# A change to a kernel

A Trainium2 kernel in raw Bass. Each change is traced through the code before it is run; then its result is given, and at the end why.

## The inputs

From the reference program:

~~~python
D_MODEL = 1024
BATCH = 1
SEQ = 256
DEPTH = 2
DEC_BATCH = 8
DEC_SEQ = 1
PAST_LEN = 256
PAGE_SIZE = 128
D_POOL = D_MODEL // 2
POOL_WINDOWS = (2, 4, 8, 16)
POOL_GROUP = D_POOL // len(POOL_WINDOWS)
POOL_HIST = max(POOL_WINDOWS) - 1
D_CONV = D_MODEL // 2
CONV_WIDTH = 3
HEAD_DIM = 64
N_HEADS = D_MODEL // HEAD_DIM
N_KV = 4
GROUP = N_HEADS // N_KV
D_ATTN = N_HEADS * HEAD_DIM
D_KV = N_KV * HEAD_DIM
ROT_DIM = HEAD_DIM // 4
ROPE_THETA = 500000.0
CMP_LEN = 32
CMP_STRIDE = 16
SEL_LEN = 64
N_SEL = 8
WINDOW = 512
Q_BLOCK = 64
FORCE_SCORE = 1.0e4
LN_EPS = 1e-5
ALPHA = (2 * DEPTH) ** 0.25
BETA = (8 * DEPTH) ** -0.25
IN_SIZES = (D_POOL, D_POOL,
            D_CONV, D_CONV, D_CONV, D_CONV,
            D_ATTN, D_KV, D_KV, D_KV, D_KV, D_KV, D_KV, 3 * N_HEADS, D_ATTN,
            3 * D_MODEL)
D_IN = sum(IN_SIZES)
kernel_name = 'nsa_pool_conv_gated_hybrid_step'
~~~

The reference program's inputs, by name, type and shape:

~~~text
x_prompt: float32 [1, 256, 1024]
x_sample: float32 [8, 1, 1024]
cache_k_cmp: float32 [2, 20, 128, 4, 64]
cache_v_cmp: float32 [2, 20, 128, 4, 64]
cache_k_sel: float32 [2, 20, 128, 4, 64]
cache_v_sel: float32 [2, 20, 128, 4, 64]
page_table: int32 [8, 2]
state_k_win: float32 [2, 8, 256, 4, 64]
state_v_win: float32 [2, 8, 256, 4, 64]
state_pool: float32 [2, 8, 15, 512]
state_conv: float32 [2, 8, 2, 512]
w_in: float32 [2, 1024, 9776]
pool_w: float32 [2, 4, 128, 128]
pool_scale: float32 [2, 512]
conv_w: float32 [2, 3, 512]
cmp_pe: float32 [2, 2, 32, 64]
cmp_w: float32 [2, 2, 2048, 64]
proj_a: float32 [2, 512, 1024]
proj_b: float32 [2, 512, 1024]
proj_c: float32 [2, 1024, 1024]
w_out: float32 [2, 1024, 1024]
ln_g: float32 [2, 1024]
ln_b: float32 [2, 1024]
~~~

## The kernel

This version passes the check below. Parts that the changes do not touch are left out, as marked.

~~~python
from contextlib import ExitStack
import numpy as np
import concourse.bass as bass
from concourse import mybir
F32 = mybir.dt.float32
F32R = mybir.dt.float32r
BF16 = mybir.dt.bfloat16
I32 = mybir.dt.int32
ALU = mybir.AluOpType
ACT = mybir.ActivationFunctionType
AX_X = mybir.AxisListType.X
P = 128
DEPTH = 2
D_MODEL = 1024
SEQ = 256
NB = 8
T = SEQ + NB
PAST = 256
KEYS = PAST + 1
HD = 64
HEADS = 16
PAIRS = HEADS // 2
GP = 2
R = 4
CT = 16
TAPS = 32
CMP_CACHED = NB * 2 * 4 * P // 2
CMP_OWN = 2 * 4 * SEQ // 2
NC = 15
KT8 = D_MODEL // P
ALPHA = (2 * DEPTH) ** 0.25
EPS = 1e-5
QK = HD ** -0.5
MASKED = -1.0e30
FLOOR = -1.0e29
WINDOWS = (2, 4, 8, 16)
HIST = 15
KC, VC, KS, KW, VS, VW, Q, NG = 0, 2, 4, 6, 8, 10, 12, 20
PU, CB, CC, CX, PZ, CZ, AZ = 21, 25, 29, 33, 37, 41, 45
KEPT = 53
LATE = 38
Y_A_HI, Y_B_HI, Y_C_HI, M_HI = VS, CZ, KC, AZ
LATE_PV = 46
ROPED = [KS, KS + 1, KW, KW + 1] + list(range(Q, Q + 8))
ROPE_PAIRS = [KS, KW] + list(range(Q, Q + 8, 2))
ROPE_AFTER = [8, 10, 16, 17, 19, 20]
RING = 5
WARM = 11
PRM = {}
# ... lines 50 to 53 left out
    _at += _n
N_PRM = _at
CST = {}
_at = 0
for _name, _n in (("rope_c", T), ("rope_s", T), ("cmp_c", CT), ("cmp_s", CT), ("ident", P), ("perm", P),
                  ("causal", P), ("cmp_mask", 2 * CT), ("own_row", NB), ("own_head", 4 * P),
                  ("inv_count", 4 * CT), ("gate_head", HEADS), ("gate_type", 3),
                  ("own_pick", GP * 2 * HD)):
    CST[_name] = (_at, _n)
    _at += _n
N_CST = _at
ST_PP, ST_PS, ST_CP, ST_CS, N_ST = 0, 60, 540, 548, 612
def make_order(l):
    order = []
    for n in range(21):
        order.append(("dense", n))
        if l and n in (2, 3):
            order.append(("pre_out", n - 2))
        if n in ROPE_AFTER:
            order.append(("rope", ROPE_AFTER.index(n)))
        if n in (9, 10):
            order.append(("cmp_swap", n - 9))
        if n == 13:
            order += [("v_rows", 0), ("v_rows", 1)]
        if n == 15:
            order.append(("v_new_in", 0))
        if n == 18:
            order.append(("v_new", 0))
    order += [("cmp_k", 0), ("gates", 0), ("cmp_v", 0), ("cmp_sum", 0), ("cmp_sum", 1), ("dense", 21),
              ("cmp_rope", 0), ("cmp_vrows", 0), ("dense", 22), ("cmp_scores", 0), ("dense", 23), ("cmp_soft", 0),
              ("dense", 24)]
    nxt = 25
    for p in range(PAIRS):
        order.append(("scores", p))
        if p == 0:
            order.append(("cmp_turn", 0))
        for g2 in range(2):
            u = 2 * p + g2
            if p > 0:
                order.append(("turn", u - 2))
            order.append(("exp", u))
            if g2:
                order.append(("scale", u - 1))
            order.append(("dense", nxt))
            nxt += 1
            if g2 and p > 0:
                order.append(("pv", p - 1))
            if g2:
                order.append(("scale", u))
            if u in POOL_AFTER:
                order.append(("pool", POOL_AFTER.index(u)))
    order += [("turn", HEADS - 2), ("one_cmp_scores", 0), ("one_scores", 0), ("dense", 41), ("turn", HEADS - 1),
              ("dense", 42), ("pv", PAIRS - 1), ("one_turn", 0), ("conv", 0), ("dense", 43), ("one_pv", 0), ("conv", 1),
              ("dense", 44), ("conv", 2), ("dense", 45), ("one_scores", 1), ("dense", 46), ("one_turn", 1),
              ("one_cmp_turn", 0), ("conv", 3), ("dense", 47), ("one_pv", 1), ("silu", 0), ("mix", 0),
              ("dense", 48), ("one_out", 0), ("silu", 1), ("mix", 1), ("dense", 49), ("conv", 4), ("mix", 2),
              ("dense", 50), ("y", 0), ("mix", 3), ("dense", 51), ("y_high", 0), ("y", 2),
              ("dense", 52), ("y_high", 1), ("y_rest", 0), ("y_high", 2)]
    for n in range(3 * GATE_RING):
        order.append(("gate", n))
        order += [[("y_rest", 1), ("y_rest", 2), ("y", 3)], [("y_high", 3)], [("y_rest", 3), ("y", 4)],
                  [("y_high", 4)], [("y_rest", 4), ("y", 5)], [("y_high", 5)], [("y_rest", 5)], [], []][n]
    for i in range(KT8):
        if i >= GATE_RING:
            order += [("gate", 3 * i + j) for j in range(3)]
        order.append(("merge", i))
    for i in range(KT8):
        order.append(("out", i))
        if i:
            order.append(("mean", i - 1))
    if l == DEPTH - 1:
        return order + [("mean", KT8 - 1), ("warm", 0), ("squares", 0), ("norm", 0)]
    order += [("pre_k", 0), ("mean", KT8 - 1), ("pre_k", 1), ("pre_k", 2), ("squares", 0)]
    order += [("pre_k", t) for t in range(3, KT8)] + [("pre_v", t) for t in range(KT8)]
    return order + [("norm", 0)]
POOL_AFTER = (1, 3, 4, 6, 7, 9, 10, 12)
GATE_RING = 3
Y_PARTS = [(CB, Y_B_HI, 4), (PU, Y_A_HI, 4)] + [(Q + 2 * n, Y_C_HI + 2 * n, 2) for n in range(4)]
ORDERS = [make_order(l) for l in range(DEPTH)]
STEPS = [(l, step, i) for l in range(DEPTH) for step, i in ORDERS[l]]
_silu = [s for s in ORDERS[0] if s[0] == "silu" or s[0] == "dense" and s[1] >= AZ]
SIGMOIDS, SIGMOIDS_BEFORE = len(_silu), {s: n + 1 for n, s in enumerate(_silu)}
SLOTS_OF_STEP = {"dense": 1, "cmp_k": 1, "cmp_v": 1, "gate": 1, "merge": 2, "out": 1, "pre_k": 1, "pre_v": 1}
COMPRESS = ("cmp_k", "cmp_v", "pre_k", "pre_v")
SLOT_OF, SLOTS, SPLIT_SLOTS = {}, 0, []
for _l, _step, _i in STEPS:
    if _step in SLOTS_OF_STEP and not (_step in ("pre_k", "pre_v") and _i):
        SLOT_OF[_l, _step, _i] = SLOTS
        if _step not in COMPRESS:
            SPLIT_SLOTS += range(SLOTS, SLOTS + SLOTS_OF_STEP[_step])
        SLOTS += SLOTS_OF_STEP[_step]
SPLIT_NO = {n: d for d, n in enumerate(SPLIT_SLOTS)}
SPLITS = len(SPLIT_SLOTS)
HI_RING = 3
D0, D1, SA, SB, PT0, PT1, OT, MI = range(8)
def banks_of(l, step, i):
    if step in ("pre_k", "pre_v"):
        return [] if i else [(PT0, PT1)[step == "pre_v"]]
    if l and step in ("cmp_k", "cmp_v"):
        return [(SB, PT0)[step == "cmp_v"]]
    if step == "dense":
        return [i % 2]
    if step == "gate":
        return [(KEPT + i) % 2]
    if step == "merge":
        return [SA, SB, PT0] if i % 2 == 0 else [PT1, OT, MI]
    if step == "out":
        return [(KEPT + 3 * KT8 + i) % 2]
# ... lines 162 to 179 left out
    return {"v_new": [SB], "cmp_k": [SA, SB], "gates": [MI],
            "cmp_v": [OT, PT0], "cmp_rope": [MI],
            "cmp_vrows": [SB], "cmp_scores": [SA], "cmp_turn": [PT0], "one_cmp_scores": [SB],
            "one_cmp_turn": [MI], "one_out": [MI]}.get(step, [])
def plan_fills():
    fill, total = {}, [0] * 8
    for l, step, i in STEPS:
        for j, b in enumerate(banks_of(l, step, i)):
            total[b] += 1
            fill[l, step, i, j] = (b, total[b])
    return fill
FILL = plan_fills()
BY_SLOT = set(SLOTS_OF_STEP)
def filled_count(l, step, i, j):
    bank, k = FILL[l, step, i, j]
    return bank, sum(1 for (_, s, _, _), (b, m) in FILL.items() if b == bank and m <= k and s not in BY_SLOT)
def plan_splits():
    split = {}
    for l, step, i in STEPS:
        if (l, step, i) in SLOT_OF and step not in COMPRESS:
            used = [SPLIT_NO[SLOT_OF[l, step, i] + j] for j in range(SLOTS_OF_STEP[step])]
            split[l, step, i] = [d + 2 for d in used if d + 2 < SPLITS]
    for l in range(DEPTH):
        for p in range(PAIRS):
            split[l, "scores", p] = split.pop((l, "dense", 25 + 2 * p))
        split[l, "norm", 0] = split[l, "out", KT8 - 1]
        split[l, "out", KT8 - 1], split[l, "out", KT8 - 2] = split[l, "out", KT8 - 2], []
    return split
SPLIT_AT = plan_splits()
SWAP_AFTER = {SLOT_OF[l, "dense", n + 1]: (l, n) for l in range(DEPTH) for n in [KC, VC] + ROPE_PAIRS}
PARAMS_AT = {SLOT_OF[l, "dense", RING]: l for l in range(DEPTH)}
ROPE_Z = [0, 2, 0, 2, 4, 6]
VECTOR_STEPS = 95
def trunk(nc, x_in, weights, params, consts, pages, kcmp, vcmp, ksel, vsel, kwin, vwin,
          y_out, kv_out, state_out, kwin_out, vwin_out):
    n_pool = kcmp.shape[1]
    with ExitStack() as ctx:
        def sb(name, shape, dt=F32):
            return ctx.enter_context(nc.sbuf_tensor(name, shape, dt))
        def sem(name):
            return ctx.enter_context(nc.semaphore(name))
        bank = [ctx.enter_context(nc.psum_tensor(f"bank{b}", [P, 512], F32)) for b in range(8)]
        def shared(name, shape, at, dt=F32R):
            return nc.alloc_sbuf_tensor_at(name, shape, dt, offset=at)
        x_hi = sb("x_hi", [P, KT8, T], F32R)
# ... lines 225 to 243 left out
        ones = sb("ones", [P, P])
        eps = sb("eps", [P, 1])
# ... lines 246 to 254 left out
        vc_one = sb("vc_one", [P, GP, P])
        bias = sb("bias", [P, 2])
        tmp = sb("tmp", [P, 3, 288])
        c_max = sb("c_max", [P, 32])
        c_sum = sb("c_sum", [P, 32])
# ... lines 260 to 264 left out
        p_cmp = sb("p_cmp", [P, CT])
        p_cmp_x = sb("p_cmp_x", [P, NB, CT])
        p_tail = sb("p_tail", [P, 2, NB])
        one_max = sb("one_max", [P, 3])
        one_sum = sb("one_sum", [P, 3])
        p_cmp_t = sb("p_cmp_t", [P, P])
        p_tail_t = sb("p_tail_t", [2 * NB, P])
        pu_one = sb("pu_one", [P, 4, NB, HIST + 1])
        pu_sum = sb("pu_sum", [P, 4, NB])
        hc_one = sb("hc_one", [P, 4, 3, NB])
        state = sb("state", [P, N_ST])
        rstd = sb("rstd", [P, T])
        NE = HIST + SEQ
        hf = h[:, LATE:KEPT, :].rearrange("p a t -> p (a t)")
        sum_a = hf[:, 0:4 * NE].rearrange("p (g t) -> p g t", g=4)
        sum_b = hf[:, 4 * NE:8 * NE].rearrange("p (g t) -> p g t", g=4)
        pc_t = hf[:, 8 * NE:8 * NE + GP * SEQ].rearrange("p (g t) -> p g t", g=GP)
        vc_at = 8 * NE + GP * SEQ
        vc_bd = hf[:, vc_at:vc_at + GP * R * P].rearrange("p (g r n) -> p g r n", g=GP, r=R)
        halves = hf[:, 0:2 * 10 * 4 * CT].rearrange("p (v s g c) -> p v s g c", v=2, s=10, g=4)
        zf = z[:, :, :].rearrange("p a t -> p (a t)")
        mf = m[:, :, :].rearrange("p a t -> p (a t)")
        q_pad = zf[:, 0:NB * GP * 32].rearrange("p (b g n) -> p b g n", b=NB, g=GP)
        pu_ext = mf[:, 0:4 * NE].rearrange("p (g t) -> p g t", g=4)
        hc_ext = mf[:, 0:4 * (2 + SEQ)].rearrange("p (g t) -> p g t", g=4)
# ... lines 290 to 301 left out
        def c(name):
            at, n = CST[name]
            return cst[:, at:at + n]
        def pr(name, i=0, n=None):
            at, size = PRM[name]
            return prm[:, at + i:at + i + (size if n is None else n)]
# ... lines 308 to 325 left out
        vector_step = sem("vector_step")
# ... lines 327 to 336 left out
        max_ready, probs_ready = sem("max_ready"), sem("probs_ready")
        early_odd = sem("early_odd_scores")
        q_pad_clear, q_pad_ready = sem("q_pad_clear"), sem("q_pad_ready")
        k_new_ready = sem("k_new_ready")
        one_max_ready, one_exped, one_probs = sem("one_max_ready"), sem("one_exped"), sem("one_probs")
        sel_v_used = sem("sel_v_used")
        sigmoids = sem("sigmoids")
        pooled, convolved = sem("pooled"), sem("convolved")
        y_ready = sem("y_ready")
        y_hi_ready, y_split = sem("y_hi_ready"), sem("y_split")
        m_hi_ready, m_split = sem("m_hi_ready"), sem("m_split")
        merged, squared, std_ready = sem("merged"), sem("squared"), sem("std_ready")
        mean_ready, squared_sum, centered = sem("mean_ready"), sem("squared_sum"), sem("centered")
        state_ready, state_staged = sem("state_ready"), sem("state_staged")
        pool_goes = sem("pool_goes")
        kv_stored, state_stored, win_copied, y_stored = (
            sem("kv_stored"), sem("state_stored"), sem("win_copied"), sem("y_stored"))
        block = ctx.enter_context(nc.Block())
        def wait_slot(eng, l, step, i, j=None):
            s = SLOT_OF[l, step, i] + (SLOTS_OF_STEP[step] - 1 if j is None else j)
            eng.wait_ge(slots_done, RING + s + 1)
        def wait_filled(eng, l, step, i, j=0):
            b, k = filled_count(l, step, i, j)
            eng.wait_ge(filled[b], k)
        def wait_emptied(eng, l, step, i, j=0):
            b, k = FILL[l, step, i, j]
            eng.wait_ge(emptied[b], k)
        @block.sync
        def _(sp):
            def load(row, i):
                return sp.dma_start(ring[:, i % RING, :, :], weights[row].rearrange("a p (k n) -> (a p) k n", k=KT8)
                                    ).then_inc(landed[i % RING], 16)
            def swap(l, first):
                for n in (first, first + 1):
                    wait_emptied(sp, l, "dense", n)
                if first in ROPE_PAIRS:
                    u = ROPE_PAIRS.index(first)
                    if u == 0:
                        sp.wait_ge(z_clear, 1)
                    if 2 <= u < 4:
                        sp.wait_ge(roped, l * len(ROPED) + 2 * (u - 1))
                    if u >= 4:
                        sp.wait_ge(cmp_in_ready, 2 * l + u - 3)
                    dst = ROPE_Z[u]
                    for at in (0, 8, HD, HD + 8):
                        to = at + 8 if at % HD == 0 else at - 8
                        sp.dma_start(z[to:to + 8, dst:dst + 2, :], h[at:at + 8, first:first + 2, :]
                                     ).then_inc(rope_landed[u], 16)
                else:
                    if first == KC:
                        sp.wait_ge(z_clear, 1)
                    dst = 4 if first == KC else 6
                    for at in (0, HD):
                        sp.dma_start(z[HD - at:2 * HD - at, dst:dst + 2, 0:SEQ], h[at:at + HD, first:first + 2, 0:SEQ]
                                     ).then_inc(own_landed[first // VC], 16)
            load(slice(0, 1), 0)
            for k in range(KT8 // 2):
                part = slice(2 * k, 2 * k + 2)
                sp.dma_start(m[:, part, :], x_in[:, part, :]).then_inc(x_loaded[k], 16)
            load(slice(1, 2), 1)
            for n in range(2, SLOTS):
                before = n - RING
                if before >= 0:
                    sp.wait_ge(slots_done, RING + before + 1)
                load(slice(n, n + 1), n)
                if before in SWAP_AFTER:
                    swap(*SWAP_AFTER[before])
                if n in PARAMS_AT:
                    l = PARAMS_AT[n]
                    sp.wait_ge(x_ready, (l + 1) * (KT8 // 2))
                    sp.dma_start(prm[:, :], params[l]).then_inc(params_loaded, 16)
            for k in range(KT8 // 2):
                part = slice(2 * k, 2 * k + 2)
                sp.wait_ge(output_ready, k + 1)
                sp.dma_start(y_out[:, part, :], m[:, part, :]).then_inc(y_stored, 16)
            sp.wait_ge(y_stored, KT8 // 2 * 16)
        @block.gpsimd
        def _(pool):
            pool.dma_start(page[:, :], pages).then_inc(pages_loaded, 16)
            pool.memset(ones[:, :], 1.0 / D_MODEL).then_inc(ones_ready, 1)
            pool.memset(eps[:, :], EPS)
            pool.memset(zf, 0.0).then_inc(z_clear, 1)
# ... lines 419 to 430 left out
            def load_pages(l, cache, dst_of, landed_sem):
                with pool.Fori(0, NB) as b:
                    for half in range(2):
                        pg = pool.value_load(page[0:1, bass.ds(b * 2 + half, 1)], min_val=0, max_val=n_pool - 1)
                        pool.dma_start(dst_of(b, half), cache[bass.ds(l, 1), bass.ds(pg, 1)].rearrange(
                            "a b p n -> (a b p) n" if len(cache.shape) == 4 else "a b p g n -> (a b p) g n")
                            ).then_inc(landed_sem, 16)
            def cmp_dst(view):
                return lambda b, half: view[:, bass.ds(b * 2 + half, 1), :].rearrange("p s t -> p (s t)")
            def go():
                pool.sem_inc(pool_goes, 1)
# ... lines 442 to 499 left out
        def _(pe):
            pe.sem_inc(slots_done, RING)
            def keep_warm(times, columns):
                for n in range(times):
                    pe.matmul(bank[OT][:, 0:columns], ones[:, :], c("rope_c")[:, 0:columns] if columns > P else ones[:, :],
                              start=True, stop=True)
            pe.wait_ge(ones_ready, 1)
            keep_warm(WARM, P)
            for l in range(DEPTH):
                def weight(i):
                    s = i % RING
                    pe.wait_ge(landed[s], (i // RING + 1) * 16)
                    return ring[:, s]
                def split_weight_at(i):
                    d = SPLIT_NO[i]
                    pe.wait_ge(w_lo_ready, d + 1)
                    return w_hi[:, d % HI_RING], w_lo[:, i % RING]
                def out_bank(step, i, j=0):
                    b, k = FILL[l, step, i, j]
                    if k > 1:
                        pe.wait_ge(emptied[b], k - 1)
                    return bank[b]
                def done(ins, step, i, j=0):
                    b, _ = FILL[l, step, i, j]
                    ins.then_inc(filled[b], 1)
                def product(out, w, rhs, k0=0, kn=KT8, ready=None):
                    w_high, w_rest = w
                    for k in range(kn):
                        if ready:
                            ready(k)
                        high, rest = rhs(k)
                        pe.matmul(out, w_high[:, k0 + k, :], high, start=(k == 0), stop=False)
                        pe.matmul(out, w_rest[:, k0 + k, :], high, start=False, stop=False)
                        ins = pe.matmul(out, w_high[:, k0 + k, :], rest, start=False, stop=(k == kn - 1))
                    return ins
                def own_scores(out, n, keys):
                    for q in range(2):
                        for gp in range(GP):
                            for b4 in range(4):
                                b = 4 * q + b4
                                ins = pe.matmul(out[32 * b4:32 * b4 + 32, 0:n], q_pad[:, b, gp, :], keys(b, gp),
                                                start=(q == 0 and gp == 0), stop=(q == 1 and gp == 1),
                                                skip_group_check=True)
                    return ins
                def cached_tap(out, w, which, tap):
                    return pe.matmul(out[:, 0:CMP_CACHED // KT8].rearrange("p (n m) -> p n m", m=32), w[:, tap, :],
                                     tap_view[which][:, tap], start=(tap == 0), stop=(tap == KT8 - 1))
                def x_tile(k):
                    return x_hi[:, k, :], x_lo[:, k, :]
                for step, i in ORDERS[l]:
# ... lines 550 to 627 left out
                    elif step == "cmp_sum":
# ... lines 629 to 631 left out
                        if l:
                            wait_emptied(pe, l - 1, "pre_v" if i else "pre_k", 0)
                        for half in range(2):
                            for g2 in range(2):
# ... lines 636 to 677 left out
                        def late_scores(g2, br):
                            rows = slice(g2 * HD, g2 * HD + HD)
                            pe.matmul(late[g2][:, br * 2 * P:(br + 1) * 2 * P], h[rows, tile, P:2 * P],
                                      h[rows, (KS, KW)[br] + gp, 0:2 * P], start=(br == 0), stop=False,
                                      skip_group_check=True)
                        def early_scores(g2):
                            rows = slice(g2 * HD, g2 * HD + HD)
                            return pe.matmul(early[:, g2 * 2 * P:(g2 + 1) * 2 * P].rearrange("p (a n) -> p a n", a=2),
                                             h[rows, tile, 0:P], h[rows, KS + gp:KW + gp + 1:KW - KS, 0:P],
                                             start=(g2 == 1), stop=False, skip_group_check=True)
                        def masked(bank_, parts, j):
                            done(pe.matmul(parts, ident_b[:, :],
                                           causal_b[:, :].unsqueeze(1).to_broadcast([P, parts.shape[1], P]),
                                           start=False, stop=True, skip_group_check=True), step, i, j)
# ... lines 692 to 813 left out
                    elif step == "out":
                        def merge_tile(k):
                            return h_r[:, M_HI + k, :], m_lo[:, k, :]
# ... lines 817 to 819 left out
                        elif i == 0:
                            outs = [out_bank(step, n)[:, 0:T] for n in range(2)]
                            ws = []
                            for ks in (range(0, KT8 - 1), range(KT8 - 1, KT8)):
                                for n in range(2):
                                    if n == len(ws):
                                        ws.append(split_weight_at(SLOT_OF[l, step, n]))
                                    for k in ks:
                                        if n == 0:
                                            pe.wait_ge(m_split, l * KT8 + k + 1)
                                        high, rest = merge_tile(k)
                                        w_high, w_rest = ws[n]
                                        pe.matmul(outs[n], w_high[:, k, :], high, start=(k == 0), stop=False)
                                        pe.matmul(outs[n], w_rest[:, k, :], high, start=False, stop=False)
                                        ins = pe.matmul(outs[n], w_high[:, k, :], rest, start=False,
                                                        stop=(k == KT8 - 1))
                                    if k == KT8 - 1:
                                        ins.then_inc(slots_done, 1)
                    elif step == "mean":
                        wait_emptied(pe, l, "out", i)
                        ins = pe.matmul(bank[SA][:, 0:T], ones[:, :], z[:, i, :], start=(i == 0), stop=(i == KT8 - 1))
                        if i == KT8 - 1:
                            ins.then_inc(mean_ready, 1)
                    elif step == "warm":
                        keep_warm(4, T)
                    elif step == "squares":
                        for k in range(KT8):
                            if k % 2 == 0:
                                pe.wait_ge(squared, l * 4 + k // 2 + 1)
                            ins = pe.matmul(bank[SB][:, 0:T], ones[:, :], m[:, k, :], start=(k == 0),
                                            stop=(k == KT8 - 1))
                        ins.then_inc(squared_sum, 1)
        @block.scalar
        def _(act):
            def round_weight(slot, d):
                act.activation(w_hi[:, d % HI_RING], ring[:, slot % RING], ACT.Copy).then_inc(w_hi_ready, 1)
            act.wait_ge(landed[0], 16)
            round_weight(0, 0)
            for k in range(KT8 // 2):
                act.wait_ge(x_loaded[k], 16)
                act.activation(x_hi[:, 2 * k:2 * k + 2, :], m[:, 2 * k:2 * k + 2, :], ACT.Copy
                               ).then_inc(x_hi_ready, 1)
            act.wait_ge(landed[1], 16)
            round_weight(1, 1)
            for l in range(DEPTH):
                def emptied_by(ins, step, i, j=0):
                    ins.then_inc(emptied[FILL[l, step, i, j][0]], 1)
                def cached_out(layer, step, which):
                    b = FILL[layer, step, 0, 0][0]
                    src = bank[b][:, :].rearrange("p (b t g n) -> p t b g n", b=NB, t=2, g=4)
                    for t in range(2):
                        ins = act.activation(halves[:, which, 0:NB, :, 8 * t:8 * t + 8], src[:, t], ACT.Copy)
                    ins.then_inc(emptied[b], 1)
                def round_next(step, i, which=None):
                    for n, d in enumerate(SPLIT_AT.get((l, step, i), [])):
                        if which is not None and n != which:
                            continue
                        slot = SPLIT_SLOTS[d]
                        act.wait_ge(landed[slot % RING], (slot // RING + 1) * 16)
                        if d >= HI_RING:
                            act.wait_ge(slots_done, RING + SPLIT_SLOTS[d - HI_RING] + 1)
                        round_weight(slot, d)
                for step, i in ORDERS[l]:
                    if step != "norm":
                        round_next(step, i)
                    if step == "dense":
# ... lines 886 to 891 left out
                        if i >= AZ:
                            act.activation(h[:, i, :], src, ACT.Sigmoid).then_inc(sigmoids, 1)
                        else:
                            if i == NG:
# ... lines 896 to 903 left out
                    elif step == "pre_out":
                        wait_slot(act, l - 1, "pre_v" if i else "pre_k", 0)
                        cached_out(l - 1, "pre_v" if i else "pre_k", i)
                    elif step in ("cmp_k", "cmp_v"):
# ... lines 908 to 947 left out
                    elif step == "one_cmp_scores":
                        act.wait_ge(one_max_ready, 3 * l + 1)
                        act.activation(p_cmp[:, 0:NC], bank[SB][:, 0:NC], ACT.Exp, bias=one_max[:, 2:3],
                                       accum_out=one_sum[:, 2:3]).then_inc(emptied[SB], 1)
                    elif step == "one_scores":
                        act.wait_ge(one_max_ready, 3 * l + 2 + i)
                        emptied_by(act.activation(p_one[:, i, :], bank[(SA, PT0)[i]][:, 0:KEYS], ACT.Exp,
                                                  bias=one_max[:, i:i + 1],
                                                  accum_out=one_sum[:, i:i + 1]), step, i)
                    elif step == "one_turn":
                        wait_filled(act, l, step, i)
                        emptied_by(act.activation(p_one_t[:, i, :], bank[(PT1, SB)[i]][:, 0:2 * P], ACT.Copy), step, i)
                    elif step == "one_pv" and i == 1:
                        wait_filled(act, l, step, i)
                        emptied_by(act.activation(o_one, bank[OT][:, :], ACT.Copy), step, i)
                    elif step == "silu":
                        wait_filled(act, l, "one_scores", 1)
# ... lines 965 to 968 left out
                    elif step == "y_high":
                        src, dst, tiles = Y_PARTS[i]
                        act.wait_ge(y_ready, len(Y_PARTS) * l + i + 1)
                        if i == 1:
                            act.wait_ge(kv_stored, (l + 1) * 16)
                        act.activation(h_r[:, dst:dst + tiles, :], h[:, src:src + tiles, :], ACT.Copy
                                       ).then_inc(y_hi_ready, 1)
                    elif step == "gate":
                        tile, j = divmod(i, 3)
                        if tile >= GATE_RING:
                            act.wait_ge(merged, l * KT8 + tile - GATE_RING + 1)
                        wait_slot(act, l, step, i)
                        emptied_by(act.activation(g[:, tile % GATE_RING, j, :], bank[FILL[l, step, i, 0][0]][:, 0:T],
                                                  ACT.Sigmoid), step, i)
                    elif step == "merge":
                        act.wait_ge(merged, l * KT8 + i + 1)
                        act.activation(h_r[:, M_HI + i, :], m[:, i, :], ACT.Copy).then_inc(m_hi_ready, 1)
                    elif step == "norm":
                        for k in range(4):
                            act.wait_ge(centered, l * 4 + k + 1)
                            act.activation(m[:, 2 * k:2 * k + 2, :], z[:, 2 * k:2 * k + 2, :], ACT.Square
                                           ).then_inc(squared, 1)
                        act.wait_ge(squared_sum, l + 1)
                        act.activation(rstd[:, :], bank[SB][:, 0:T], ACT.Sqrt, bias=eps[:, :]).then_inc(std_ready, 1)
                        round_next(step, i)
                        for n in range(KT8):
                            if n % 2 == 0:
                                act.wait_ge(scaled, l * 4 + n // 2 + 1)
                            out = m if l == DEPTH - 1 else x_hi
                            ins = act.activation(out[:, n, :], z[:, n, :], ACT.Identity, bias=pr("ln_b", n, 1))
                            if n % 2:
                                ins.then_inc(output_ready if l == DEPTH - 1 else x_hi_ready, 1)
        @block.vector
        def _(dve):
            def rest_of_weight(slot, d):
                dve.tensor_tensor(w_lo[:, slot % RING], ring[:, slot % RING], w_hi[:, d % HI_RING].bitcast(F32),
                                  ALU.subtract).then_inc(w_lo_ready, 1)
            def rest_of_input(k):
                dve.tensor_tensor(x_lo[:, 2 * k:2 * k + 2, :], m[:, 2 * k:2 * k + 2, :],
                                  x_hi[:, 2 * k:2 * k + 2, :].bitcast(F32), ALU.subtract).then_inc(x_ready, 1)
            dve.wait_ge(w_hi_ready, 1)
            rest_of_weight(0, 0)
            for k in range(KT8 // 2):
                dve.wait_ge(x_hi_ready, k + 1)
                rest_of_input(k)
            dve.wait_ge(w_hi_ready, 2)
            rest_of_weight(1, 1)
            for l in range(DEPTH):
                steps = [0]
                def link(ins):
                    steps[0] += 1
                    ins.then_inc(vector_step, 1)
                    dve.wait_ge(vector_step, l * VECTOR_STEPS + steps[0])
                def emptied_by(ins, step, i, j=0):
                    ins.then_inc(emptied[FILL[l, step, i, j][0]], 1)
                    wait_emptied(dve, l, step, i, j)
                def rotate(src, psum, cos, sin, scratch):
                    dve.tensor_tensor(scratch, psum, sin, ALU.mult)
                    return dve.tensor_tensor(src, src, cos, ALU.mult)
                def rest_next(step, i, which=None):
                    for n, d in enumerate(SPLIT_AT.get((l, step, i), [])):
                        if which is not None and n != which:
                            continue
                        dve.wait_ge(w_hi_ready, d + 1)
                        rest_of_weight(SPLIT_SLOTS[d], d)
                for step, i in ORDERS[l]:
                    if step not in ("scores", "merge", "norm"):
                        rest_next(step, i)
                    if step == "dense" and i >= AZ:
                        dve.wait_ge(sigmoids, l * SIGMOIDS + SIGMOIDS_BEFORE[step, i])
                        emptied_by(dve.tensor_tensor(h[:, i, :], h[:, i, :], bank[FILL[l, step, i, 0][0]][:, 0:T],
                                                     ALU.mult), step, i)
                    if step == "cmp_k":
# ... lines 1042 to 1064 left out
                    if step == "rope":
# ... lines 1066 to 1071 left out
                        link(dve.tensor_tensor(tiles, tiles, c("rope_c").unsqueeze(1).to_broadcast([P, 2, T]),
                                               ALU.mult))
                        dve.tensor_tensor(tiles, tiles, swapped, ALU.add).then_inc(roped, 2)
                        dve.wait_ge(roped, l * len(ROPED) + 2 * i + 2)
                    elif step == "v_new_in":
# ... lines 1077 to 1149 left out
                    elif step == "cmp_scores":
# ... lines 1151 to 1162 left out
                        dve.tensor_tensor(cs[:, :, :], cs[:, :, :], c_max[:, :].unsqueeze(2).to_broadcast([P, 32, CT]),
                                          ALU.subtract).then_inc(cmp_shifted, 1)
                        dve.wait_ge(cmp_shifted, l + 1)
                    elif step == "cmp_soft":
# ... lines 1167 to 1177 left out
                    elif step == "scores":
# ... lines 1179 to 1182 left out
                        dve.tensor_reduce(u_max[:, :, 2:4], bank[MI][:, :].rearrange("p (g a n) -> p g a n", g=2, a=2),
                                          AX_X, ALU.max, negate=True).then_inc(max_ready, 1)
                        wait_filled(dve, l, step, i, 1)
                        dve.tensor_reduce(u_max[:, 1, 0:2], bank[SB][:, :].rearrange("p (a n) -> p a n", a=2),
                                          AX_X, ALU.max, negate=True).then_inc(max_ready, 1)
                        dve.wait_ge(max_ready, l * HEADS + 2 * i + 2)
                    elif step == "exp":
# ... lines 1190 to 1346 left out
                    elif step == "y_rest":
                        lo, hi, tiles = Y_PARTS[i]
                        dve.wait_ge(y_hi_ready, len(Y_PARTS) * l + i + 1)
                        dve.tensor_tensor(h_r[:, lo:lo + tiles, :], h[:, lo:lo + tiles, :],
                                          h_r[:, hi:hi + tiles, :].bitcast(F32), ALU.subtract).then_inc(y_split, 1)
                    elif step == "merge":
                        rest_next(step, i, 0)
                        for j in range(3):
                            wait_emptied(dve, l, "gate", 3 * i + j)
                        wait_slot(dve, l, step, i, 0)
                        banks = [bank[FILL[l, step, i, j][0]] for j in range(3)]
                        emptied_by(dve.tensor_tensor(m[:, i, :], g[:, i % GATE_RING, 0, :], banks[0][:, 0:T], ALU.mult),
                                   step, i, 0)
                        emptied_by(dve.tensor_tensor(tmp[:, 0, 0:T], g[:, i % GATE_RING, 1, :], banks[1][:, 0:T], ALU.mult),
                                   step, i, 1)
                        wait_emptied(dve, l, step, i, 0)
                        wait_emptied(dve, l, step, i, 1)
                        link(dve.tensor_tensor(m[:, i, :], m[:, i, :], tmp[:, 0, 0:T], ALU.add))
                        rest_next(step, i, 1)
                        wait_slot(dve, l, step, i, 1)
                        emptied_by(dve.tensor_tensor(tmp[:, 1, 0:T], g[:, i % GATE_RING, 2, :], banks[2][:, 0:T], ALU.mult),
                                   step, i, 2)
                        wait_emptied(dve, l, step, i, 2)
                        dve.tensor_tensor(m[:, i, :], m[:, i, :], tmp[:, 1, 0:T], ALU.add).then_inc(merged, 1)
                        dve.wait_ge(merged, l * KT8 + i + 1)
                        dve.wait_ge(m_hi_ready, l * KT8 + i + 1)
                        dve.tensor_tensor(m_lo[:, i, :], m[:, i, :], h_r[:, M_HI + i, :].bitcast(F32), ALU.subtract
                                          ).then_inc(m_split, 1)
                    elif step == "out":
                        dve.tensor_tensor(z[:, i, :], x_hi[:, i, :].bitcast(F32), x_lo[:, i, :].bitcast(F32),
                                          ALU.add).then_inc(residual, 1)
                        dve.wait_ge(residual, l * KT8 + i + 1)
                        wait_slot(dve, l, step, i)
                        emptied_by(dve.scalar_tensor_tensor(out=z[:, i, :], in0=z[:, i, :], scalar=ALPHA,
                                                            in1=bank[FILL[l, step, i, 0][0]][:, 0:T],
                                                            op0=ALU.mult, op1=ALU.add), step, i)
                    elif step == "norm":
                        dve.wait_ge(mean_ready, l + 1)
                        wait_emptied(dve, l, "out", KT8 - 1)
                        wait_emptied(dve, l, "out", KT8 - 2)
                        for k in range(4):
                            part = z[:, 2 * k:2 * k + 2, :]
                            dve.tensor_tensor(part, part, bank[SA][:, 0:T].unsqueeze(1).to_broadcast([P, 2, T]),
                                              ALU.subtract).then_inc(centered, 1)
                            dve.wait_ge(centered, l * 4 + k + 1)
                        dve.wait_ge(std_ready, l + 1)
                        link(dve.reciprocal(rstd[:, :], rstd[:, :]))
                        dve.wait_ge(state_stored, (l + 1) * 16)
                        for k in range(4):
                            for n in (2 * k, 2 * k + 1):
                                ins = dve.scalar_tensor_tensor(out=z[:, n, :], in0=z[:, n, :],
                                                               scalar=pr("ln_g", n, 1), in1=rstd[:, :],
                                                               op0=ALU.mult, op1=ALU.mult)
                            ins.then_inc(scaled, 1)
                        if l == DEPTH - 1:
                            break
                        dve.wait_ge(scaled, (l + 1) * 4)
                        rest_next(step, i)
                        for k in range(4):
                            dve.wait_ge(x_hi_ready, (l + 1) * 4 + k + 1)
                            for n in (2 * k, 2 * k + 1):
                                ins = dve.scalar_tensor_tensor(out=x_lo[:, n, :], in0=z[:, n, :],
                                                               scalar=pr("ln_b", n, 1),
                                                               in1=x_hi[:, n, :].bitcast(F32),
                                                               op0=ALU.add, op1=ALU.subtract)
                            ins.then_inc(x_ready, 1)
                        dve.wait_ge(x_ready, (l + 2) * 4)
                assert steps[0] == VECTOR_STEPS, f"VECTOR_STEPS is {steps[0]}"
def _constants():
    t = {k: np.zeros((P, n), np.float32) for k, (_, n) in CST.items()}
# ... lines 1417 to 1419 left out
    cpos = (np.arange(NC) * CT + TAPS - 1).astype(np.float32)
    for cos, sin, at in (("rope_c", "rope_s", pos), ("cmp_c", "cmp_s", cpos)):
        ang = (at[None, :] * inv[:, None]).astype(np.float32).astype(np.float64)
        n = len(at)
# ... lines 1424 to 1456 left out
def kernel(**inputs):
# ... lines 1458 to 1460 left out
    D = DEPTH
    def tiles(w):
        _, kk, n = w.shape
        return w.reshape(D, kk // P, P, n // P, P).transpose(0, 3, 2, 1, 4).reshape(D, n // P, P, kk // P * P)
# ... lines 1465 to 1469 left out
    w_in = a["w_in"]
    def part(name, n):
        return w_in[:, :, at[name]:at[name] + n]
    ng = np.zeros((D, D_MODEL, P), np.float32)
    ng[:, :, 0:48] = w_in[:, :, at["ng"] + (head[None, :] * 3 + np.arange(3)[:, None]).reshape(-1)]
    first = tiles(np.concatenate([part("kc", 256), part("vc", 256), part("ks", 256), part("kw", 256),
                                  part("vs", 256), part("vw", 256), w_in[:, :, at["q"] + by_head], ng], axis=2))
# ... lines 1477 to 1490 left out
    def by_part(v, n):
        return v.reshape(D, n, P).transpose(0, 2, 1)
# ... lines 1493 to 1502 left out
    def cache_cols(v):
        return v.reshape(D, pool_n, P, GP, P).transpose(0, 1, 4, 3, 2)
    def cache_chunks(v):
        return v.reshape(D, pool_n, KT8, 2, KT8, 4, HD).transpose(0, 1, 3, 6, 4, 5, 2).reshape(D, pool_n, P, 4 * HD)
# ... lines 1507 to 1518 left out
    for name in arrays:
        arrays[name] = np.ascontiguousarray(arrays[name])
        args.append(nc.dram_tensor(name + "_dram", arrays[name].shape, mybir.dt.from_np(arrays[name].dtype),
                                   kind="ExternalInput").ap())
    for name, shape in outs.items():
        args.append(nc.dram_tensor(name + "_dram", shape, F32, kind="ExternalOutput").ap())
# ... lines 1525 to 1531 left out
    def p_of(v):
        return v[:, 0:SEQ].reshape(D, 1, SEQ, 4, HD)
    def s_of(v):
        return v[:, SEQ:T].reshape(D, NB, 1, 4, HD)
# ... lines 1536 to 1548 left out
~~~

## The check

Each version is built for the chip and then run in the instruction-level simulator with its race detector on. The run must end, and the outputs must be finite and agree with the reference within bounds. A version can fail by a data race, a semaphore race, a deadlock, NaN or inf, wrong values, a read of memory that it has not written, or a refusal by the build. The simulator fills memory that was never written with NaN and refuses most reads of bytes that still belong to an earlier tile. The race detector takes semaphore waits and drains, with what follows from them, as order. Queue order serves between TensorE's matmuls and transposes, except in the row-tile case below; on another engine it does not order a compute instruction's write after an earlier compute instruction's read, whatever the distance. It also counts as data races, when nothing orders them, two engines on one PSUM bank and 32-partition quadrant, reads included; two matmuls from different row tiles of one tiling mode into one bank and quadrant; and two Pool instructions in which different Q7 cores both read or both write the same 16 partitions, the cores being counted from each operand's start partition. A wait on an engine's compute instruction covers its earlier compute instructions. Most reads of SBUF or PSUM bytes last written under another tensor's name are refused, padding included.

## Change 1, to the kernel above

~~~diff
--- before.py
+++ after.py
@@ -63,6 +63,8 @@
     _at += _n
 N_CST = _at
 ST_PP, ST_PS, ST_CP, ST_CS, N_ST = 0, 60, 540, 548, 612
+AFTER_OUT = {1: [("shift", 0)], 3: [("square", 0), ("square", 1)], 4: [("square", 2), ("square", 3)],
+             5: [("square", 4)], 6: [("square", 5)]}
 def make_order(l):
     order = []
     for n in range(21):
@@ -118,13 +120,11 @@
             order += [("gate", 3 * i + j) for j in range(3)]
         order.append(("merge", i))
     for i in range(KT8):
-        order.append(("out", i))
-        if i:
-            order.append(("mean", i - 1))
+        order += [("out", i)] + AFTER_OUT.get(i, [])
     if l == DEPTH - 1:
-        return order + [("mean", KT8 - 1), ("warm", 0), ("squares", 0), ("norm", 0)]
-    order += [("pre_k", 0), ("mean", KT8 - 1), ("pre_k", 1), ("pre_k", 2), ("squares", 0)]
-    order += [("pre_k", t) for t in range(3, KT8)] + [("pre_v", t) for t in range(KT8)]
+        return order + [("mean", 0), ("square", 6), ("square", 7), ("norm", 0)]
+    order += [("pre_k", 0), ("mean", 0), ("pre_k", 1), ("square", 6), ("square", 7)]
+    order += [("pre_k", t) for t in range(2, KT8)] + [("pre_v", t) for t in range(KT8)]
     return order + [("norm", 0)]
 POOL_AFTER = (1, 3, 4, 6, 7, 9, 10, 12)
 GATE_RING = 3
@@ -209,7 +209,7 @@
 SWAP_AFTER = {SLOT_OF[l, "dense", n + 1]: (l, n) for l in range(DEPTH) for n in [KC, VC] + ROPE_PAIRS}
 PARAMS_AT = {SLOT_OF[l, "dense", RING]: l for l in range(DEPTH)}
 ROPE_Z = [0, 2, 0, 2, 4, 6]
-VECTOR_STEPS = 95
+VECTOR_STEPS = 105
 def trunk(nc, x_in, weights, params, consts, pages, kcmp, vcmp, ksel, vsel, kwin, vwin,
           y_out, kv_out, state_out, kwin_out, vwin_out):
     n_pool = kcmp.shape[1]
@@ -274,6 +274,7 @@
         hc_one = sb("hc_one", [P, 4, 3, NB])
         state = sb("state", [P, N_ST])
         rstd = sb("rstd", [P, T])
+        z_shift, z_sum, mean_sq = tmp[:, 0, 0:T], tmp[:, 1, 0:T], tmp[:, 2, 0:T]
         NE = HIST + SEQ
         hf = h[:, LATE:KEPT, :].rearrange("p a t -> p (a t)")
         sum_a = hf[:, 0:4 * NE].rearrange("p (g t) -> p g t", g=4)
@@ -346,7 +347,9 @@
         y_hi_ready, y_split = sem("y_hi_ready"), sem("y_split")
         m_hi_ready, m_split = sem("m_hi_ready"), sem("m_split")
         merged, squared, std_ready = sem("merged"), sem("squared"), sem("std_ready")
-        mean_ready, squared_sum, centered = sem("mean_ready"), sem("squared_sum"), sem("centered")
+        mean_ready, squared_sum = sem("mean_ready"), sem("squared_sum")
+        shift_sum, shift_ready, shifted = sem("shift_sum"), sem("shift_ready"), sem("shifted")
+        z_summed, mean_squared, var_ready = sem("z_summed"), sem("mean_squared"), sem("var_ready")
         state_ready, state_staged = sem("state_ready"), sem("state_staged")
         pool_goes = sem("pool_goes")
         kv_stored, state_stored, win_copied, y_stored = (
@@ -835,20 +838,21 @@
                                                         stop=(k == KT8 - 1))
                                     if k == KT8 - 1:
                                         ins.then_inc(slots_done, 1)
+                    elif step == "shift":
+                        wait_emptied(pe, l, "out", 0)
+                        pe.matmul(bank[SA][:, 0:T], ones[:, :], z[:, 0, :], start=True, stop=True).then_inc(shift_sum, 1)
+                    elif step == "square":
+                        pe.wait_ge(squared, l * KT8 + i + 1)
+                        ins = pe.matmul(bank[SB][:, 0:T], ones[:, :], h[:, i, :], start=(i == 0), stop=(i == KT8 - 1))
+                        if i == KT8 - 1:
+                            ins.then_inc(squared_sum, 1)
                     elif step == "mean":
-                        wait_emptied(pe, l, "out", i)
-                        ins = pe.matmul(bank[SA][:, 0:T], ones[:, :], z[:, i, :], start=(i == 0), stop=(i == KT8 - 1))
-                        if i == KT8 - 1:
-                            ins.then_inc(mean_ready, 1)
-                    elif step == "warm":
-                        keep_warm(4, T)
-                    elif step == "squares":
-                        for k in range(KT8):
-                            if k % 2 == 0:
-                                pe.wait_ge(squared, l * 4 + k // 2 + 1)
-                            ins = pe.matmul(bank[SB][:, 0:T], ones[:, :], m[:, k, :], start=(k == 0),
-                                            stop=(k == KT8 - 1))
-                        ins.then_inc(squared_sum, 1)
+                        pe.wait_ge(shift_ready, l + 1)
+                        pe.wait_ge(z_summed, l * (KT8 - 2) + KT8 - 2)
+                        pe.matmul(bank[SA][:, 0:T], ones[:, :], z_sum, start=True, stop=False)
+                        wait_emptied(pe, l, "out", KT8 - 1)
+                        pe.matmul(bank[SA][:, 0:T], ones[:, :], z[:, KT8 - 1, :], start=False, stop=True
+                                  ).then_inc(mean_ready, 1)
         @block.scalar
         def _(act):
             def round_weight(slot, d):
@@ -983,13 +987,20 @@
                     elif step == "merge":
                         act.wait_ge(merged, l * KT8 + i + 1)
                         act.activation(h_r[:, M_HI + i, :], m[:, i, :], ACT.Copy).then_inc(m_hi_ready, 1)
+                    elif step == "shift":
+                        act.wait_ge(shift_sum, l + 1)
+                        act.activation(z_shift, bank[SA][:, 0:T], ACT.Copy, scale=float(KT8)).then_inc(shift_ready, 1)
+                    elif step == "square":
+                        if i < 2:
+                            act.wait_ge(shifted, l + 1)
+                        else:
+                            wait_emptied(act, l, "out", i)
+                        act.activation(h[:, i, :], z[:, i, :], ACT.Square).then_inc(squared, 1)
                     elif step == "norm":
-                        for k in range(4):
-                            act.wait_ge(centered, l * 4 + k + 1)
-                            act.activation(m[:, 2 * k:2 * k + 2, :], z[:, 2 * k:2 * k + 2, :], ACT.Square
-                                           ).then_inc(squared, 1)
-                        act.wait_ge(squared_sum, l + 1)
-                        act.activation(rstd[:, :], bank[SB][:, 0:T], ACT.Sqrt, bias=eps[:, :]).then_inc(std_ready, 1)
+                        act.wait_ge(mean_ready, l + 1)
+                        act.activation(mean_sq, bank[SA][:, 0:T], ACT.Square).then_inc(mean_squared, 1)
+                        act.wait_ge(var_ready, l + 1)
+                        act.activation(rstd[:, :], rstd[:, :], ACT.Sqrt, bias=eps[:, :]).then_inc(std_ready, 1)
                         round_next(step, i)
                         for n in range(KT8):
                             if n % 2 == 0:
@@ -1022,9 +1033,9 @@
                 def emptied_by(ins, step, i, j=0):
                     ins.then_inc(emptied[FILL[l, step, i, j][0]], 1)
                     wait_emptied(dve, l, step, i, j)
-                def rotate(src, psum, cos, sin, scratch):
-                    dve.tensor_tensor(scratch, psum, sin, ALU.mult)
-                    return dve.tensor_tensor(src, src, cos, ALU.mult)
+                def sum_up(first, i):
+                    dve.tensor_tensor(z_sum, first, z[:, i, :], ALU.add).then_inc(z_summed, 1)
+                    dve.wait_ge(z_summed, l * (KT8 - 2) + i)
                 def rest_next(step, i, which=None):
                     for n, d in enumerate(SPLIT_AT.get((l, step, i), [])):
                         if which is not None and n != which:
@@ -1376,19 +1387,35 @@
                         dve.tensor_tensor(z[:, i, :], x_hi[:, i, :].bitcast(F32), x_lo[:, i, :].bitcast(F32),
                                           ALU.add).then_inc(residual, 1)
                         dve.wait_ge(residual, l * KT8 + i + 1)
-                        wait_slot(dve, l, step, i)
-                        emptied_by(dve.scalar_tensor_tensor(out=z[:, i, :], in0=z[:, i, :], scalar=ALPHA,
-                                                            in1=bank[FILL[l, step, i, 0][0]][:, 0:T],
-                                                            op0=ALU.mult, op1=ALU.add), step, i)
+                        if i == 2:
+                            dve.wait_ge(shift_ready, l + 1)
+                            dve.tensor_tensor(z[:, 0:2, :], z[:, 0:2, :], z_shift.unsqueeze(1).to_broadcast([P, 2, T]),
+                                              ALU.subtract).then_inc(shifted, 1)
+                            dve.wait_ge(shifted, l + 1)
+                            sum_up(z[:, 0, :], 1)
+                        psum = bank[FILL[l, step, i, 0][0]][:, 0:T]
+                        if i < 2:
+                            wait_slot(dve, l, step, i)
+                            emptied_by(dve.scalar_tensor_tensor(out=z[:, i, :], in0=z[:, i, :], scalar=ALPHA, in1=psum,
+                                                                op0=ALU.mult, op1=ALU.add), step, i)
+                        else:
+                            link(dve.scalar_tensor_tensor(out=z[:, i, :], in0=z[:, i, :], scalar=ALPHA, in1=z_shift,
+                                                          op0=ALU.mult, op1=ALU.subtract))
+                            wait_slot(dve, l, step, i)
+                            emptied_by(dve.tensor_tensor(z[:, i, :], z[:, i, :], psum, ALU.add), step, i)
+                            if i < KT8 - 1:
+                                sum_up(z_sum, i)
                     elif step == "norm":
-                        dve.wait_ge(mean_ready, l + 1)
-                        wait_emptied(dve, l, "out", KT8 - 1)
-                        wait_emptied(dve, l, "out", KT8 - 2)
+                        dve.wait_ge(mean_squared, l + 1)
                         for k in range(4):
+                            if k == 1:
+                                dve.wait_ge(squared_sum, l + 1)
+                                dve.tensor_tensor(rstd[:, :], bank[SB][:, 0:T], mean_sq, ALU.subtract
+                                                  ).then_inc(var_ready, 1)
+                                dve.wait_ge(var_ready, l + 1)
                             part = z[:, 2 * k:2 * k + 2, :]
-                            dve.tensor_tensor(part, part, bank[SA][:, 0:T].unsqueeze(1).to_broadcast([P, 2, T]),
-                                              ALU.subtract).then_inc(centered, 1)
-                            dve.wait_ge(centered, l * 4 + k + 1)
+                            link(dve.tensor_tensor(part, part, bank[SA][:, 0:T].unsqueeze(1).to_broadcast([P, 2, T]),
+                                                   ALU.subtract))
                         dve.wait_ge(std_ready, l + 1)
                         link(dve.reciprocal(rstd[:, :], rstd[:, :]))
                         dve.wait_ge(state_stored, (l + 1) * 16)
~~~

### Trace

1. The diff, hunk by hunk.
 - `AFTER_OUT`, `make_order`: new steps `shift` and `square`, one `mean`; `warm` and `squares` go.
 - `VECTOR_STEPS` 95 to 105.
 - `z_shift`, `z_sum`, `mean_sq` are views of `tmp` rows 0, 1, 2.
 - Semaphores: `centered` goes; `shift_sum`, `shift_ready`, `shifted`, `z_summed`, `mean_squared`, `var_ready` come.
 - PE: `shift` into SA, `square` from `h[:, i, :]` into SB, `mean` into SA.
 - ACT: the shift copy, squares into `h` tiles 0..7, `mean_sq`, Sqrt of `rstd` in place.
 - DVE: `rotate` goes, `sum_up` comes; the `out` and `norm` bodies change.

2. Order per layer: out0, out1, shift, out2, out3, square0, square1, out4, square2, square3, out5, square4, out6, square5, out7. Layer 0 goes on with pre_k0, mean, pre_k1, square6, square7, the other pre steps, norm. Layer 1: mean, square6, square7, norm. Each square occurs once, so `start=(i == 0)` and `stop=(i == KT8 - 1)` frame one group.

3. `VECTOR_STEPS`: `out` adds a `link` for i = 2..7, six; `norm` adds four. 95 + 10 = 105. The assertion closes this.

4. `z_summed`: i = 2 first calls `sum_up(z[:, 0, :], 1)`, waiting for 6l+1, then `sum_up(z_sum, 2)` for 6l+2; i = 6 reaches 6l+6; i = 7 makes no call. PE waits `l * (KT8 - 2) + KT8 - 2`, the same: 6, then 12. `z_sum` holds tiles 0..6, and the second `mean` matmul adds tile 7. `squared` rises by eight per layer and PE waits `l * KT8 + i + 1`: 1..8, 9..16.

5. Does the first trip close a cycle of waits? PE computes out0 and out1 together under `i == 0`, from weights rounded earlier. DVE out0 then needs the weight for out2, rounded by ACT at its out0; that waits for the slot of merge 7, already done. DVE empties out0, PE runs `shift`, ACT `shift` signals `shift_ready`. Before it, ACT's out1 rounding waits for slot out0. DVE out2 takes the weight ACT rounds at out2, after the shift, then waits `shift_ready`. No cycle here.

6. Middle trip: PE sits at square0 before out4. ACT square0 waits `shifted`, raised by DVE out2 before that step's slot wait. ACT out3 had rounded the weight for out5, needing slot out2, which PE completed. PE square2 and square3 need emptied out2 and out3; both products precede them on PE. DVE out3 needs only ACT's out3 rounding. The same holds for square4 (out4) and square5 (out5).

7. Last trip: `plan_splits` moves the out6 entry to out7 and the out7 entry to norm. ACT out7 rounds layer 1's dense 0, reusing the high slot of out5, so it waits on slot out5. DVE out7 follows. PE `mean` needs z_summed 6 and emptied out7. ACT squares 6 and 7 need emptied out6 and out7, not `mean`. ACT norm waits `mean_ready`, DVE norm waits `mean_squared` and, at k = 1, `squared_sum`; neither is needed by PE beforehand. It runs through.

8. SA: merge 6 last read it on DVE, before out0 was emptied, for which `shift` waits. ACT reads the shift sum; PE `mean` overwrites after `shift_ready`. ACT reads it for `mean_sq` after `mean_ready`; DVE reads only after `mean_squared`. No two engines meet. SB: DVE reads after `squared_sum`; ACT no longer reads it. Between squares PE writes D0, D1 and PT0, other banks; per the Trainium skill on PSUM, a first matmul clears bits only in its own bank and written quadrants. So the SB sum survives. Layer 1 reuse comes after dense products gated by `x_ready`, raised after these reads.

9. `h` tiles 0..7: can a square overwrite something live? `Y_C_HI = KC`, so `h_r` tiles 0..7 held the C high parts, read by PE merges and DVE `y_rest`. ACT square0 waits `shifted`, which follows PE's `shift` and so all merges; DVE's reads precede its own signal. The `kv_stored` wait at `y_high` 1 precedes the writes to those tiles, so the cache stores ended. PE reads each tile as `h`, the name ACT just wrote in full, T columns. Layer 1's ACT write of `h[:, 0]` waits for a later PE product, covering these reads.

10. Could `m_lo`, whose declaration is left out, share those tiles? It is written at merge 0 while merges 1..7 still need `h_r` 0..7, so the passing program could not place it there. The placement of `tap_view` and the other `shared` tensors is left out and is not guessed at.

11. `tmp`: merge ends by waiting `merged`, closing row 1; row 0 was closed by `link`. ACT writes row 0 after `shift_sum`, which follows emptied out0. DVE reads it after `shift_ready`. PE's read of row 1 is covered by `mean_ready`, then `mean_squared`, before DVE goes on. Row 2 is written by ACT before DVE reads it, and DVE waits `var_ready` on that read.

12. `z`: the in-place subtraction of tiles 0 and 1 at out2 follows PE's read of tile 0, through `shift_sum` and `shift_ready`. `residual` is waited before the new read, the linked result before the PSUM add, `emptied_by` before `sum_up`. The norm subtraction overwrites `z` read by ACT squares: `mean_squared` comes from a later ACT instruction, and a wait covers earlier ones. PE's read of tile 7 is covered by `mean_ready`.

13. `rstd`: DVE writes variance, ACT takes Sqrt after `var_ready`, DVE waits `std_ready` before the reciprocal. Layer 0's last readers were closed by the `scaled` wait. `m` no longer holds squares; layer 1's ACT writes follow `scaled`, after DVE's m_lo subtraction and after ACT's own merge reads, which `m_hi_ready` passed to DVE.

14. Values: `ones` is 1/1024, so a 128-row sum times 8 is that tile's mean s. Tiles 0 and 1 become z − s; others ALPHA·x − s + psum. SB − SA² is the variance, and subtracting SA gives z minus its mean. Near-mean shifting keeps cancellation small. The Trainium skill gives ACTIVATE as func(scale·in + bias), so the scaled Copy is legal. Each new DVE instruction has at most one PSUM input and all start at partition 0.

15. `rotate` is deleted. No printed line calls it: the printed rope multiplies `tiles` directly. Lines around `cmp_rope` are left out, so a remaining call cannot be excluded. No printed line waits on `centered` either.

16. Forecast: the riskiest new access is ACT's square into `h` 0..7 over the C high parts, closed by `act.wait_ge(shifted, l + 1)`. The printed lines show no fault; the remaining doubt is left-out callers and aliases. A pass is expected.

Verdict before the run: it passes the check (chance of passing: 84 in 100).

### Result

The version passed the check. It also gave the right result on a Trainium2 chip.

## Why change 1 passed

A near version failed with a data race:

~~~text
PsumBankConflict: PSUM bank conflict (core 0): Activation READ(bank2) and the earlier DVE READ(bank2) both use PSUM bank 2, partitions 0-31, and nothing orders them: the earlier instruction is DVE instruction #504 and engine Activation is only synchronized with DVE instructions through #503.
Prior Instruction I-10263 : DVE TensorTensor wait:S[mean_ready]>=1 out=[dt.float32@z_set:[[2112, 128], [1, 528]]] in=[dt.float32@z_set:[[2112, 128], [1, 528]], dt.float32@bank2_set:[[512, 128], [0, 2], [1, 264]]] op=AluOpType.subtract  update:S[vector_step]++1
[cut]
~~~

From that version to this one:

~~~diff
--- before.py
+++ after.py
@@ -1407,8 +1407,7 @@
                                 sum_up(z_sum, i)
                     elif step == "norm":
-                        dve.wait_ge(mean_ready, l + 1)
+                        dve.wait_ge(mean_squared, l + 1)
                         for k in range(4):
                             if k == 1:
-                                dve.wait_ge(mean_squared, l + 1)
                                 dve.wait_ge(squared_sum, l + 1)
                                 dve.tensor_tensor(rstd[:, :], bank[SB][:, 0:T], mean_sq, ALU.subtract
~~~

The tightest place is bank SA, index 2, in `norm`. ACT now reads it for `mean_sq`, and DVE reads it four times in the subtraction of the mean. Both depend on PE's `mean_ready`, which orders neither reader against the other. The line that keeps them apart is `dve.wait_ge(mean_squared, l + 1)` before the loop: ACT raises `mean_squared` when its `ACT.Square` has read the bank.

The near version waited there for `mean_ready` and took `mean_squared` only at `k == 1`. Its message fits exactly: DVE TensorTensor I-10263, the `k == 0` subtraction, waits `S[mean_ready]>=1` and reads bank2, and an Activation READ of bank2 is unordered with it. Moving the wait ahead of the loop closes the pair.

The rule comes from the check and the PSUM page of the Trainium skill: two engines may not access one bank and quadrant at once, reads included. By that page such a pair can raise an error and return wrong data on trn2; no chip run of the near version is shown. The kernel before the change had no such pair: ACT squared SBUF `z`, and only DVE read SA in `norm`.

The trace in hindsight. The forecast was right. Step 8 decided it: ACT reads SA "after `mean_ready`; DVE reads only after `mean_squared`". Step 9 found the `h` overwrite safe, and step 16 ranked it riskiest, while the near version failed at SA.

Two false steps, both harmless. Step 6: "DVE out3 needs only ACT's out3 rounding"; it also waits for PE through `wait_slot(dve, l, step, i)`. PE issues out3 before square0, so no cycle follows. Step 8: "Between squares PE writes D0, D1 and PT0" leaves out SA, which `mean` writes between square5 and square6; SA is another bank too, so the SB sum still survives.

The counts recompute: 95 + 6 + 4 = 105, and `z_summed` 6 then 12. Step 9's layer 1 write of `h[:, 0]` rested on left-out lines, as did step 8's SA and SB reuse. The pass settles the left-out `rotate` callers and, in the simulator, the unseen `shared` aliases.

To carry over. When a change gives a second engine a read of a PSUM bank, check that one reader's completion is waited on before the other's first read; a shared wait on the producer does not order the two readers.
